# A change to a kernel

A Trainium2 kernel in Tile for eight cores. Each change is traced through the code before it is run; then its result is given, and at the end why.

## The inputs

From the reference program:

~~~python
D_MODEL = 1024
BATCH = 1
SEQ = 2048
DEPTH = 2
N_A_LAYERS = DEPTH // 2
N_B_LAYERS = DEPTH - N_A_LAYERS
CHUNK = 128
A_EXPAND = 2
A_WIDTH = A_EXPAND * D_MODEL
A_GROUPS = 16
A_GROUP_DIM = A_WIDTH // A_GROUPS
HEAD_DIM = 64
N_Q_HEADS = D_MODEL // HEAD_DIM
N_KV_HEADS = max(1, N_Q_HEADS // 8)
Q_PER_KV = N_Q_HEADS // N_KV_HEADS
B_WIDTH = N_Q_HEADS * HEAD_DIM
KV_WIDTH = N_KV_HEADS * HEAD_DIM
WINDOW = 128
ROPE_THETA = 10000.0
EPS = 1e-5
kernel_name = "yoco_gmlp_swa_sink_hybrid"
_drawn_inputs = setup_float32
def setup_float32(seed: int = 0) -> dict:
    key = jax.random.key(0)
    ks = jax.random.split(key, 20)
    f32 = jnp.float32
    nrm = lambda k, shp, sc: jax.random.normal(k, shp, f32) * sc
    return {
        "x": nrm(ks[0], (BATCH, SEQ, D_MODEL), 1.0),
        "a_norm_g": 1.0 + nrm(ks[1], (N_A_LAYERS, D_MODEL), 0.02),
        "a_w_in": nrm(ks[2], (N_A_LAYERS, D_MODEL, 3 * A_WIDTH), D_MODEL ** -0.5),
        "a_ln_g": 1.0 + nrm(ks[3], (N_A_LAYERS, A_WIDTH), 0.02),
        "a_ln_b": nrm(ks[4], (N_A_LAYERS, A_WIDTH), 0.02),
        "a_ws": nrm(ks[5], (N_A_LAYERS, A_GROUPS, CHUNK, CHUNK), 0.5 * CHUNK ** -0.5),
        "a_bs": 1.0 + nrm(ks[6], (N_A_LAYERS, A_GROUPS, CHUNK), 0.02),
        "a_w_out": nrm(ks[7], (N_A_LAYERS, A_WIDTH, D_MODEL), 0.5 * A_WIDTH ** -0.5),
        "kv_norm_g": 1.0 + nrm(ks[8], (D_MODEL,), 0.02),
        "w_kv": nrm(ks[9], (D_MODEL, 2 * KV_WIDTH), D_MODEL ** -0.5),
        "b_kv": nrm(ks[10], (2 * KV_WIDTH,), 0.02),
        "b_norm_g": 1.0 + nrm(ks[11], (N_B_LAYERS, D_MODEL), 0.02),
        "b_w_in": nrm(ks[12], (N_B_LAYERS, D_MODEL, 2 * B_WIDTH), D_MODEL ** -0.5),
        "b_bq": nrm(ks[13], (N_B_LAYERS, B_WIDTH), 0.02),
        "b_sinks": nrm(ks[14], (N_B_LAYERS, N_Q_HEADS), 1.0),
        "b_w_out": nrm(ks[15], (N_B_LAYERS, B_WIDTH, D_MODEL), B_WIDTH ** -0.5),
        "final_norm_g": 1.0 + nrm(ks[16], (D_MODEL,), 0.02),
    }
def setup_float32(seed=0):
    import zlib
    import numpy as np
    out = dict(_drawn_inputs(seed))
    spreads = {}
    factors = {'a_norm_g': 5.861,
     'a_ln_g': 8.0,
     'a_ln_b': 8.0,
     'a_bs': 8.0,
     'kv_norm_g': 8.0,
     'b_kv': 4.956,
     'b_norm_g': 8.0,
     'b_bq': 8.0,
     'b_sinks': 64.0,
     'final_norm_g': 8.179}
    for name, (base, spread) in spreads.items():
        noise = np.random.default_rng([zlib.crc32(name.encode()), seed]).standard_normal(out[name].shape)
        drawn = base * np.exp(spread * noise) if base else spread * noise
        out[name] = __import__('jax').numpy.asarray(drawn.astype(out[name].dtype))
    for name, factor in factors.items():
        out[name] = (out[name] * factor).astype(out[name].dtype)
    return out
def setup_inputs():
    return {k: jnp.asarray(v).astype(jnp.bfloat16) for k, v in setup_float32(0).items()}
~~~

## The kernel

This version passes the check below.

~~~python
import ml_dtypes
import numpy as np
from concourse import bass, mybir
from concourse.libnrt import PhysicalAddress, get_dma_mask_from_physical, logical_to_physical_core_id
BF = mybir.dt.bfloat16
F32 = mybir.dt.float32
ALU = mybir.AluOpType
ACT = mybir.ActivationFunctionType
AX = mybir.AxisListType
EPS = 1e-5
NEG = -1.0e30
def input_shard_spec():
    return {"x": (None, ("core_a", "core_b", "hbm"), None)}
def _tables():
    pos = np.arange(2048, dtype=np.float32)
    inv = (np.float32(10000.0) ** (-np.arange(0, 64, 2, dtype=np.float32) / np.float32(64))).astype(np.float32)
    ang = (pos[:, None] * inv[None, :]).astype(np.float32)
    cos, sin = np.cos(ang), np.sin(ang)
    t = np.concatenate([cos, cos, -sin, sin], axis=1).astype(np.float32)
    t = t.reshape(8, 2, 128, 128).transpose(0, 2, 1, 3).reshape(8, 128, 256)
    neg = np.zeros((8, 128, 1), np.float32)
    neg[0] = NEG / 64
    return np.ascontiguousarray(np.concatenate([t, neg], axis=2))
def _masks():
    p, f = np.arange(128)[:, None], np.arange(128)[None, :]
    mc, ml = (f >= p), (f <= p)
    m = np.concatenate([mc, ml], axis=1)
    return np.ascontiguousarray(m.astype(ml_dtypes.bfloat16))
def kernel(tc, ins, outs):
    with tc.manual_schedule(engines={mybir.EngineType.PE, mybir.EngineType.Activation, mybir.EngineType.DVE, mybir.EngineType.SP}):
        _kernel(tc, ins, outs)
def _kernel(tc, ins, outs):
    nc = tc.nc
    out = outs[0]
    table = nc.inline_tensor(_tables(), name="rope_table")
    eye_t = nc.inline_tensor(np.eye(128, dtype=ml_dtypes.bfloat16), name="eye_table")
    mask_t = nc.inline_tensor(_masks(), name="mask_table")
    with tc.tile_pool(name="const", bufs=1) as cp, tc.tile_pool(name="work", bufs=2) as wk, \
            tc.tile_pool(name="wts", bufs=13) as wp, \
            tc.tile_pool(name="ps", bufs=1, space=bass.MemoryType.PSUM) as pp:
        def bank(i, shape, dt=F32):
            return pp.tile(shape, dt, tag=f"b{i}", name=f"ps{i}")
        ident = cp.tile([128, 128], BF, name="ident")
        nc.scalar.dma_start(ident[:], eye_t[:, :])
        gla = cp.tile([8, 128], BF, name="gla")
        x = cp.tile([128, 2, 1024], BF, name="x")
        nc.sync.dma_start(x[:, 0, :], ins["x"][0, 0:128, :])
        nc.sync.dma_start(gla[:], ins["a_norm_g"][0].rearrange("(k p) -> k p", p=128))
        nc.sync.dma_start(x[:, 1, :], ins["x"][0, 128:256, :])
        wv = ins["a_w_in"][0].rearrange("(k p) n -> p k n", p=128)
        def wload(view, k0, n0, eng=nc.sync):
            t = wp.tile([128, 4, 512], BF, tag="w", name="w")
            eng.dma_start(t[:], view[:, k0:k0 + 4, n0:n0 + 512])
            return t
        def wload_rows(view, f0):
            t = wp.tile([128, 2, 1024], BF, tag="w", name="wr")
            nc.sync.dma_start(t[:], view[:, f0:f0 + 2, :])
            return t
        Wv = []
        for nb in range(2):
            Wv.append([wload(wv, k0, 2048 + nb * 512) for k0 in (0, 4)])
            if nb == 1:
                ws = cp.tile([128, 1, 2048], BF, name="ws", tag="T4a")
                nc.sync.dma_start_transpose(ws[:], ins["a_ws"][0].rearrange("g t s -> (g t) s"))
        masks = cp.tile([128, 256], BF, name="masks")
        mc4 = masks[:, 0:128].unsqueeze(1).to_broadcast([128, 4, 128])
        mc = masks[:, 0:128]
        gl = cp.tile([48, 128], BF, name="gl")
        nc.gpsimd.dma_start(gl[16:32, :], ins["a_ln_g"][0].rearrange("(k p) -> k p", p=128))
        nc.gpsimd.dma_start(gl[32:48, :], ins["a_ln_b"][0].rearrange("(k p) -> k p", p=128))
        nc.gpsimd.dma_start(gl[0:8, :], ins["b_norm_g"][0].rearrange("(k p) -> k p", p=128))
        nc.gpsimd.dma_start(gl[8:16, :], ins["kv_norm_g"][:].rearrange("(k p) -> k p", p=128))
        nc.gpsimd.dma_start(masks[:], mask_t[:, :])
        bqr = cp.tile([1, 1024], BF, name="bqr")
        nc.gpsimd.dma_start(bqr[:], ins["b_bq"][:])
        bkvr = cp.tile([1, 256], BF, name="bkvr")
        nc.gpsimd.dma_start(bkvr[:], ins["b_kv"][:].rearrange("(o n) -> o n", o=1))
        sk = cp.tile([128, 16], BF, name="sk")
        nc.gpsimd.dma_start(sk[:], ins["b_sinks"][0].partition_broadcast(128))
        tab = cp.tile([128, 257], F32, name="tab")
        pid = nc.gpsimd.partition_id()
        nc.gpsimd.dma_start(tab[:], table[bass.ds(pid, 1), :, :].rearrange("o p n -> (o p) n"))
        mhalf = cp.tile([128, 1], F32, name="mhalf")
        nc.vector.memset(mhalf[:], -0.5)
        ones = cp.tile([128, 512], BF, name="ones")
        nc.vector.memset(ones[:], 1.0)
        ones_f = cp.tile([128, 128], F32, name="ones_f")
        nc.vector.memset(ones_f[:], 1.0)
        warm = bank(7, [128, 512])
        act_table = cp.tile([128, 1], F32, name="act_table")
        nc.scalar.activation(act_table[:], mhalf[:], ACT.Silu)
        for _ in range(5):
            nc.tensor.matmul(warm[:], ones[:, 0:128], ones[:], start=True, stop=True)
        def pow_rs(dst, src, scale):
            t = wk.tile([128, 1], F32, tag="pw", name="pw")
            nc.vector.tensor_scalar(t[:], src, scale, EPS, ALU.mult, ALU.add)
            nc.gpsimd.tensor_tensor(dst, t[:], mhalf[:], ALU.pow)
        ga_ps = bank(6, [128, 8], BF)
        nc.tensor.transpose(ga_ps[:], gla[:], ident[0:8, 0:8])
        ag = cp.tile([128, 8], F32, name="ag")
        nc.vector.tensor_copy(ag[:], ga_ps[:])
        ident_f = cp.tile([128, 128], F32, name="ident_f")
        xT = cp.tile([128, 8, 256], BF, name="xT", tag="T4d")
        rx = cp.tile([128, 2], F32, name="rx")
        ssx = [wk.tile([128, 1], F32, tag="ss", name="ss") for c in range(2)]
        for c in range(2):
            junk = wk.tile([128, 1024], BF, tag="junk", name="junk", bufs=1)
            nc.scalar.activation(junk[:], x[:, c, :], ACT.Square, accum_out=ssx[c][:])
            for hh in range(2):
                tp = bank(c * 2 + hh, [128, 4, 128], BF)
                for k in range(4):
                    kk = hh * 4 + k
                    nc.tensor.transpose(tp[:, k, :], x[:, c, kk * 128:(kk + 1) * 128], ident[:])
                nc.vector.tensor_tensor(xT[:, hh * 4:hh * 4 + 4, c * 128:(c + 1) * 128], tp[:], ag[:, hh * 4:hh * 4 + 4].unsqueeze(2).to_broadcast([128, 4, 128]), ALU.mult)
        Wv += [[wload(wv, k0, 2048 + nb * 512, nc.scalar) for k0 in (0, 4)] for nb in (2, 3)]
        Wu, Wg = [], []
        for nb in range(4):
            Wg.append([wload(wv, k0, 4096 + nb * 512) for k0 in (0, 4)])
            Wu.append([wload(wv, k0, nb * 512) for k0 in (0, 4)])
            if nb == 0:
                bsb = cp.tile([128, 16, 128], BF, name="bsb", tag="gath1")
                nc.sync.dma_start(bsb[:].rearrange("p g t -> p (g t)"), ins["a_bs"][0].rearrange("g t -> (g t)").partition_broadcast(128))
        wov = ins["a_w_out"][0].rearrange("(k p) n -> p k n", p=128)
        Wo = [wload_rows(wov, f) for f in range(0, 16, 2)]
        wkv = cp.tile([128, 8, 256], BF, name="wkv")
        nc.sync.dma_start(wkv[:], ins["w_kv"][:].rearrange("(k p) n -> p k n", p=128))
        fg = cp.tile([128, 1024], BF, name="fg")
        nc.sync.dma_start(fg[:], ins["final_norm_g"][:].partition_broadcast(128))
        wbv = ins["b_w_in"][0].rearrange("(k p) n -> p k n", p=128)
        Wbq = [[wload(wbv, k0, nb * 512) for k0 in (0, 4)] for nb in range(2)]
        Wbg = [[wload(wbv, k0, 1024 + nb * 512) for k0 in (0, 4)] for nb in range(2)]
        wbo = ins["b_w_out"][0].rearrange("(k p) n -> p k n", p=128)
        Wbo = [wload_rows(wbo, f) for f in range(0, 8, 2)]
        vraw_ = cp.tile([128, 2, 2048], F32, name="vraw", tag="T16")
        vraw = [vraw_[:, c, :] for c in range(2)]
        vst = [cp.tile([128, 4, 6], F32, name=f"vst{c}") for c in range(2)]
        vh_ = cp.tile([128, 2, 2048], BF, name="vh", tag="T8b")
        vh = [vh_[:, c, :] for c in range(2)]
        wsT = cp.tile([128, 16, 128], BF, name="wsT", tag="T4b")
        Cc = cp.tile([128, 16, 128], F32, name="Cc", tag="T8a")
        rx2 = cp.tile([128, 2], F32, name="rx2")
        rb = cp.tile([128, 256], F32, name="rb")
        gt = cp.tile([128, 48], F32, name="gt")
        gt32 = cp.tile([128, 16], F32, name="gt32")
        def vblock(nb):
            pss = [bank(4 + c if nb == 0 else nb * 2 % 4 + c, [128, 512]) for c in range(2)]
            for kh in ((0, 8),) if nb else ((0, 4), (4, 8)):
                for c in range(2):
                    for k in range(*kh):
                        nc.tensor.matmul(pss[c][:], xT[:, k, c * 128:(c + 1) * 128], Wv[nb][k // 4][:, k % 4, :], start=(k == 0), stop=(k == 7))
            for c in range(2):
                nc.scalar.copy(vraw[c][:, nb * 512:(nb + 1) * 512], pss[c][:])
                nc.vector.bn_stats(vst[c][:, nb, :], pss[c][:])
        vblock(0)
        for c in range(2):
            pow_rs(rx[:, c:c + 1], ssx[c][:], 1.0 / 1024)
        nc.vector.tensor_copy(ident_f[:], ident[:])
        nc.vector.tensor_tensor(rx2[:], rx[:], rx[:], ALU.mult)
        dgs = []
        for c in range(2):
            dg = wk.tile([128, 128], F32, tag="dg", name="dg")
            nc.vector.tensor_scalar(dg[:], ident_f[:], rx[:, c:c + 1], None, ALU.mult)
            dgs.append(dg)
        vblock(1)
        rb_ps = bank(7, [128, 256])
        for c in range(2):
            nc.tensor.matmul(rb_ps[:, c * 128:(c + 1) * 128], ones_f[:], dgs[c][:], start=True, stop=True)
        nc.scalar.copy(rb[:], rb_ps[:])
        gt_ps = bank(6, [128, 48], BF)
        nc.tensor.transpose(gt_ps[:], gl[:], ident[0:48, 0:48])
        nc.vector.tensor_copy(gt[:], gt_ps[:])
        lng, lnb = gt[:, 16:32], gt[:, 32:48]
        nc.vector.tensor_scalar(gt32[:], gt[:, 0:16], 32.0, None, ALU.mult)
        bg, kvg = gt32[:, 0:8], gt32[:, 8:16]
        nc.vector.tensor_tensor(wsT[:], ws[:].rearrange("p o (g t) -> p (o g) t", g=16), mc.unsqueeze(1).to_broadcast([128, 16, 128]), ALU.mult)
        vblock(2)
        rss = {}
        def cc_mm(q):
            rs = bank(4 + q, [128, 4, 128])
            nc.tensor.matmul(rs[:].rearrange("p a b -> p (a b)"), ones[:, 0:128], wsT[:, q * 4:q * 4 + 4, :].rearrange("p a b -> p (a b)"), start=True, stop=True)
            rss[q] = rs
        def make_cc(q):
            for g in range(4):
                gi = q * 4 + g
                nc.scalar.activation(Cc[:, gi, :], rss[q][:, g, :], ACT.Copy, scale=lnb[:, gi:gi + 1])
            sl_ = slice(q * 4, q * 4 + 4)
            nc.gpsimd.tensor_tensor(Cc[:, sl_, :], Cc[:, sl_, :], bsb[:, sl_, :], ALU.add)
        vblock(3)
        for q in range(4):
            cc_mm(q)
        mv = cp.tile([128, 2, 2], F32, name="mv")
        for c in range(2):
            nc.vector.bn_aggr(mv[:, c, :], vst[c][:].rearrange("p a b -> p (a b)"))
        sv_ = cp.tile([128, 2], F32, name="sv_")
        nc.vector.tensor_tensor(sv_[:], mv[:, :, 1], rx2[:], ALU.mult)
        nc.vector.tensor_scalar(sv_[:], sv_[:], EPS, None, ALU.add)
        rv = cp.tile([128, 2], F32, name="rv")
        nc.gpsimd.tensor_tensor(rv[:], sv_[:], mhalf[:].to_broadcast([128, 2]), ALU.pow)
        sc_ = cp.tile([128, 2], F32, name="sc_")
        nm = cp.tile([128, 1], F32, name="nm")
        def make_vh():
            nc.vector.tensor_tensor(sc_[:], rv[:], rx[:], ALU.mult)
            nc.vector.tensor_scalar(nm[:], mv[:, 1, 0:1], sc_[:, 1:2], -1.0, ALU.mult, ALU.mult)
            nc.vector.tensor_scalar(vh[0][:], vraw[0][:], mv[:, 0, 0:1], sc_[:, 0:1], ALU.subtract, ALU.mult)
            nc.scalar.activation(vh[1][:], vraw[1][:], ACT.Identity, bias=nm[:], scale=sc_[:, 1:2])
        yT = cp.tile([128, 16, 256], BF, name="yT", tag="T8c")
        uss = {}
        LAG = 3
        for i in range(16 + LAG):
            if i < 16:
                nb, co = i // 4, (i % 4) * 128
                ps_u, ps_g = bank(i % 2, [128, 256]), bank(2 + i % 2, [128, 256])
                for k in range(8):
                    nc.tensor.matmul(ps_g[:], Wg[nb][k // 4][:, k % 4, co:co + 128], xT[:, k, :], start=(k == 0), stop=(k == 7))
                for k in range(8):
                    nc.tensor.matmul(ps_u[:], Wu[nb][k // 4][:, k % 4, co:co + 128], xT[:, k, :], start=(k == 0), stop=(k == 7))
                gs = wk.tile([128, 256], F32, tag="gs", name="gs")
                nc.vector.tensor_tensor(gs[:], ps_g[:], rb[:], ALU.mult)
                sl = wk.tile([128, 256], F32, tag="sl", name="sl")
                nc.scalar.activation(sl[:], gs[:], ACT.Silu)
                us = wk.tile([128, 256], F32, tag="us", name="us", bufs=4)
                nc.vector.tensor_tensor(us[:], ps_u[:], sl[:], ALU.mult)
                uss[i] = us
                if i == 0:
                    make_vh()
                if i < 4:
                    make_cc(i)
            m = i - LAG
            if m >= 0:
                ps_s = bank(4 + m % 4, [128, 256])
                for c in range(2):
                    nc.tensor.matmul(ps_s[:, c * 128:(c + 1) * 128], vh[c][:, m * 128:(m + 1) * 128], wsT[:, m, :], start=True, stop=True)
                s2 = wk.tile([128, 2, 128], F32, tag="s2", name="s2")
                nc.vector.scalar_tensor_tensor(s2[:], ps_s[:].rearrange("p (c t) -> p c t", c=2), lng[:, m:m + 1], Cc[:, m, :].unsqueeze(1).to_broadcast([128, 2, 128]), ALU.mult, ALU.add)
                s3 = wk.tile([128, 256], F32, tag="s3", name="s3", bufs=2)
                nc.gpsimd.tensor_tensor(s3[:], uss[m][:], rb[:], ALU.mult)
                nc.vector.tensor_tensor(yT[:, m, :], s2[:].rearrange("p c t -> p (c t)"), s3[:], ALU.mult)
        nc.scalar.activation(act_table[:], mhalf[:], ACT.Exp)
        mli = cp.tile([128, 128], mybir.dt.int32, name="mli")
        nc.vector.tensor_copy(mli[:], masks[:, 128:256])
        skn = cp.tile([128, 16], F32, name="skn")
        for n in range(2):
            for hf in range(2):
                nc.vector.tensor_scalar(skn[:, n * 8 + hf * 4:n * 8 + hf * 4 + 4], sk[:, n * 8:n * 8 + 8].rearrange("p (j h) -> p h j", h=2)[:, hf, :], -1.0, None, ALU.mult)
        khalo = [cp.tile([128, 256], BF, name=f"khalo{hf}") for hf in range(2)]
        for hf in range(2):
            rows = slice(64 - hf * 64, 128 - hf * 64)
            nc.vector.tensor_scalar(khalo[hf][rows, :], ones[rows, 0:256], tab[rows, 256:257], None, ALU.mult)
        fg32 = cp.tile([128, 1024], F32, name="fg32", tag="T4e")
        hres = [cp.tile([128, 1024], F32, name=f"hres{c}") for c in range(2)]
        hsp = cp.tile([128, 4, 1024], BF, name="hsp", tag="T8b")
        hhi, hlo = [hsp[:, c, :] for c in range(2)], [hsp[:, 2 + c, :] for c in range(2)]
        hTk_ = cp.tile([128, 2, 8, 128], BF, name="hTk", tag="T4a")
        hTb_ = cp.tile([128, 2, 8, 128], BF, name="hTb", tag="T4b")
        hTk, hTb = [hTk_[:, c] for c in range(2)], [hTb_[:, c] for c in range(2)]
        def rnorm32_part(n, ps, base, hr):
            ss = wk.tile([128, 1], F32, tag=f"ss{n}", name="ss")
            sl_ = slice(n * 512, n * 512 + 512)
            nc.vector.tensor_tensor(hr[:, sl_], ps[:], base[:, sl_], ALU.add)
            junk = wk.tile([128, 512], BF, tag="junk2", name="junk2")
            nc.scalar.activation(junk[:], hr[:, sl_], ACT.Square, accum_out=ss[:])
            return ss
        def rnorm32_end(dst, s_):
            t = wk.tile([128, 1], F32, tag="pw", name="pw")
            nc.vector.tensor_scalar(t[:], s_[0][:], s_[1][:], 1024 * EPS, ALU.add, ALU.add)
            nc.gpsimd.tensor_tensor(dst, t[:], mhalf[:], ALU.pow)
        def wa_mm(c, pss, f0, f1):
            for f in range(f0, f1):
                for n in range(2):
                    nc.tensor.matmul(pss[n][:], yT[:, f, c * 128:(c + 1) * 128], Wo[f // 2][:, f % 2, n * 512:(n + 1) * 512], start=(f == 0), stop=(f == 15))
        rhs_ = {}
        def hchain_a(c, pss):
            rhs_[c] = wk.tile([128, 1], F32, tag="rh", name="r")
            rnorm32_end(rhs_[c][:], [rnorm32_part(n, pss[n], x[:, c, :], hres[c]) for n in range(2)])
        def hchain_b(c):
            r = rhs_[c]
            for n in range(2):
                sl_ = slice(n * 512, n * 512 + 512)
                nc.scalar.activation(hhi[c][:, sl_], hres[c][:, sl_], ACT.Copy, scale=r[:])
                nc.vector.scalar_tensor_tensor(hlo[c][:, sl_], hres[c][:, sl_], r[:], hhi[c][:, sl_], ALU.mult, ALU.subtract)
        def transpose_h_pe(c):
            tps = []
            for q in range(2):
                tp = bank(q, [128, 4, 128])
                for k in range(4):
                    kk = (q * 4 + k) * 128
                    nc.tensor.matmul(tp[:, k, :], hhi[c][:, kk:kk + 128], ident[:], start=True, stop=False)
                    nc.tensor.matmul(tp[:, k, :], hlo[c][:, kk:kk + 128], ident[:], start=False, stop=True)
                tps.append(tp)
            return tps
        def hT_dve(dst, gn, tps, c, q):
            sl_ = slice(q * 4, q * 4 + 4)
            nc.vector.tensor_tensor(dst[c][:, sl_, :], tps[q][:], gn[:, sl_].unsqueeze(2).to_broadcast([128, 4, 128]), ALU.mult)
        def hTk_act(tps, c, q):
            for k in range(4):
                nc.scalar.activation(hTk[c][:, q * 4 + k, :], tps[q][:, k, :], ACT.Copy, scale=kvg[:, q * 4 + k:q * 4 + k + 1])
        kvb = [cp.tile([128, 384], BF, name=f"kvb{i}") for i in range(3)]
        def rope(dst_a, dst_b, ps, n, c):
            cosb = tab[:, c * 128:c * 128 + 64].unsqueeze(1).to_broadcast([128, n, 64])
            p3 = ps.rearrange("p (h d) -> p h d", d=64)
            b3 = dst_b.rearrange("p (h d) -> p h d", d=64)
            nc.vector.tensor_tensor(dst_a.rearrange("p (h d) -> p h d", d=64), p3, cosb, ALU.mult)
            for hf in range(2):
                s_ = tab[:, c * 128 + 64 + hf * 32:c * 128 + 96 + hf * 32].unsqueeze(1).to_broadcast([128, n, 32])
                nc.vector.tensor_tensor(b3[:, :, hf * 32:hf * 32 + 32], p3[:, :, (1 - hf) * 32:(2 - hf) * 32], s_, ALU.mult)
        krs = {}
        vf = [cp.tile([128, 128], F32, name=f"vf{c}") for c in range(2)]
        vd = [cp.tile([128, 128], BF, name=f"vd{c}") for c in range(2)]
        def v_diff(c):
            nc.gpsimd.tensor_tensor(vd[c][:], vf[c][:], kvb[c][:, 256:384], ALU.subtract)
        def kv_mm(c):
            ps = bank(2, [128, 256])
            for k in range(8):
                nc.tensor.matmul(ps[:], hTk[c][:, k, :], wkv[:, k, :], start=(k == 0), stop=False)
            nc.tensor.matmul(ps[:], ones[0:1, 0:128], bkvr[:], start=False, stop=True)
            nc.scalar.copy(kvb[1 + c][:, 256:384], ps[:, 128:256])
            nc.scalar.copy(vf[c][:], ps[:, 128:256])
            krs[c] = ps
        def k_rope(c):
            ps = krs[c]
            ra = wk.tile([128, 128], F32, tag="ka", name="ra")
            rb_ = wk.tile([128, 128], F32, tag="kb", name="rb_")
            rope(ra[:], rb_[:], ps[:, 0:128], 2, c)
            kr = wk.tile([128, 2, 2, 64], BF, tag="kr", name="kr")
            for d in range(2):
                nc.vector.tensor_tensor(kr[:, :, d, :], ra[:].rearrange("p (h d) -> p h d", d=64), rb_[:].rearrange("p (h d) -> p h d", d=64), ALU.add)
            krs[c] = kr
        def k_tr(c):
            tp = bank(3, [128, 2, 128], BF)
            for h in range(2):
                nc.tensor.transpose(tp[:, h, :], krs[c][:, h, :, :].rearrange("p a b -> p (a b)"), ident[:])
            nc.scalar.copy(kvb[1 + c][:, 0:256], tp[:].rearrange("p a b -> p (a b)"))
        sg_ = cp.tile([128, 2, 1024], F32, name="sg", tag="T8a")
        sg = [sg_[:, c] for c in range(2)]
        gps = {}
        def gate_parts(c, n):
            ps = bank(6 + n, [128, 512])
            gps[c, n] = ps
            for k in range(8):
                yield nc.tensor.matmul(ps[:], hTb[c][:, k, :], Wbg[n][k // 4][:, k % 4, :], start=(k == 0), stop=(k == 7))
            if (c, n) != (0, 1):
                gate_tanh(c, n)
        def gate_tanh(c, n):
            nc.scalar.activation(sg[c][:, n * 512:(n + 1) * 512], gps[c, n][:], ACT.Tanh, scale=0.5)
        def gate_end(c, n):
            sl_ = slice(n * 512, n * 512 + 512)
            nc.vector.scalar_tensor_tensor(sg[c][:, sl_], sg[c][:, sl_], 1.0, gps[c, n][:], ALU.add, ALU.mult)
        qT_ = cp.tile([128, 4, 4, 128], BF, name="qT", tag="T4c")
        qT = [[qT_[:, 2 * c + n] for n in range(2)] for c in range(2)]
        qrs = {}
        def q_parts(c, n, bk):
            ps = bank(bk, [128, 512])
            qrs[c, n] = ps
            for k in range(8):
                yield nc.tensor.matmul(ps[:], hTb[c][:, k, :], Wbq[n][k // 4][:, k % 4, :], start=(k == 0), stop=False)
            yield nc.tensor.matmul(ps[:], ones[0:1, 0:128], bqr[:, n * 512:(n + 1) * 512], start=False, stop=True)
        def q_mm(*args):
            for _ in q_parts(*args):
                pass
        def q_rope(c, n):
            ps = qrs[c, n]
            a = wk.tile([128, 512], F32, tag="qa", name="qa")
            b = wk.tile([128, 512], F32, tag="qb", name="qb")
            rope(a[:], b[:], ps[:], 8, c)
            qr = wk.tile([128, 512], BF, tag="qr", name="qr")
            nc.gpsimd.tensor_tensor(qr[:], a[:], b[:], ALU.add)
            qrs[c, n] = qr
        def q_tr(c, n, bk, evac=nc.scalar.copy):
            tp = bank(bk, [128, 4, 128], BF)
            for j in range(4):
                nc.tensor.transpose(tp[:, j, :], qrs[c, n][:, j * 128:(j + 1) * 128], ident[:])
            if c == 1:
                evac(qT[c][n][:], tp[:])
            else:
                for hf in range(2):
                    rows = slice(hf * 64, hf * 64 + 64)
                    evac(qT0[hf][n][rows], tp[rows])
        yy = cp.tile([128, 4, 1024], BF, name="yy", tag="T8c")
        yB = [yy[:, c] for c in range(2)]
        qT0 = [qT[0], [yy[:, 2, n * 512:(n + 1) * 512].rearrange("p (j t) -> p j t", j=4) for n in range(2)]]
        nc.gpsimd.memset(qT_[64:128, 0:2], 1.0)
        nc.gpsimd.memset(yy[0:64, 2], 1.0)
        units = [(c, n, hf) for c in (1, 0) for n in range(2) for hf in range(2)]
        st = {}
        def hs(t, n, hf):
            return t[:, n * 512:(n + 1) * 512].rearrange("p (j h d) -> p h j d", h=2, d=64)[:, hf, :, :]
        def scores(u):
            c, n, hf = units[u]
            prev, cur = kvb[c], kvb[c + 1]
            rows = slice(hf * 64, hf * 64 + 64)
            b0 = u % 2 * 2
            pps, cps = bank(b0, [128, 4, 128]), bank(b0 + 1, [128, 4, 128])
            for j in range(4):
                if c == 0:
                    nc.tensor.matmul(pps[:, j, :], qT0[hf][n][:, j, :], khalo[hf][:, n * 128:(n + 1) * 128], start=True, stop=True)
                else:
                    nc.tensor.matmul(pps[:, j, :], qT[c][n][rows, j, :], prev[rows, n * 128:(n + 1) * 128], start=True, stop=True)
            qc = qT[1][n] if c else qT0[hf][n]
            for j in range(4):
                nc.tensor.matmul(cps[:, j, :], qc[rows, j, :], cur[rows, n * 128:(n + 1) * 128], start=True, stop=True)
            st[u] = dict(pps=pps, cps=cps)
        def select(u):
            s = st[u]
            nc.vector.copy_predicated(s["pps"][:], mli[:].unsqueeze(1).to_broadcast([128, 4, 128]), s["cps"][:])
        def rowmax(u):
            s = st[u]
            s["mx"] = wk.tile([128, 4], F32, tag="mx", name="mx")
            nc.vector.reduce_max(s["mx"][:], s["pps"][:], AX.X)
        def negmax(u):
            c, n, hf = units[u]
            s = st[u]
            s0 = n * 8 + hf * 4
            nb = wk.tile([128, 4], F32, tag="nb", name="nb")
            nc.vector.scalar_tensor_tensor(nb[:], s["mx"][:], -0.125, skn[:, s0:s0 + 4], ALU.mult, ALU.min)
            es = wk.tile([128, 4], F32, tag="es", name="es")
            nc.gpsimd.tensor_tensor(es[:], nb[:], skn[:, s0:s0 + 4], ALU.subtract)
            s["nb"], s["es"] = nb, es
        def exps(u):
            c, n, hf = units[u]
            s = st[u]
            P = wk.tile([128, 4, 128], BF, tag="P", name="P")
            dn = wk.tile([128, 4], F32, tag="dn", name="dn")
            for j in range(4):
                nc.scalar.activation(P[:, j, :], s["pps"][:, j, :], ACT.Exp, bias=s["nb"][:, j:j + 1], scale=0.125, accum_out=dn[:, j:j + 1])
            nc.scalar.activation(s["es"][:], s["es"][:], ACT.Exp)
            den = wk.tile([128, 4], F32, tag="den", name="den")
            nc.gpsimd.tensor_tensor(den[:], dn[:], s["es"][:], ALU.add)
            s["P"], s["den"] = P, den
        def p_tr(u, bk=4, evac=nc.scalar.copy):
            c, n, hf = units[u]
            s = st[u]
            tp = bank(bk, [128, 4, 128], BF)
            for j in range(4):
                nc.tensor.transpose(tp[:, j, :], s["P"][:, j, :], ident[:])
            pr = wk.tile([128, 4, 128], BF, tag="pr", name="pr")
            evac(pr[:], tp[:])
            s["pr"] = pr
        def recip(u):
            c, n, hf = units[u]
            s = st[u]
            den = s["den"]
            nc.vector.reciprocal(den[:], den[:])
            sd = wk.tile([128, 4, 64], F32, tag="sd", name="sd")
            nc.gpsimd.tensor_tensor(sd[:], hs(sg[c], n, hf), den[:].unsqueeze(2).to_broadcast([128, 4, 64]), ALU.mult)
            s["sd"] = sd
        def pmask(u):
            s = st[u]
            pr = s["pr"]
            pTc = wk.tile([128, 4, 128], BF, tag="pTc", name="pTc")
            nc.vector.tensor_tensor(pTc[:], pr[:], mc4, ALU.mult)
            s["pTc"] = pTc
        def pv(u, bk=5):
            c, n, hf = units[u]
            s = st[u]
            vp = kvb[c][:, 256 + n * 64:256 + n * 64 + 64]
            vc = vd[c][:, n * 64:n * 64 + 64]
            o = bank(bk, [128, 4, 64])
            for j in range(4):
                nc.tensor.matmul(o[:, j, :], s["pr"][:, j, :], vp, start=True, stop=False)
                nc.tensor.matmul(o[:, j, :], s["pTc"][:, j, :], vc, start=False, stop=True)
            s["o"] = o
        def y_out(u):
            c, n, hf = units[u]
            s = st[u]
            nc.vector.scalar_tensor_tensor(hs(yB[c], n, hf), s["o"][:], 0.5, s["sd"][:], ALU.mult, ALU.mult)
        yBT = [yy[:, 2 + c].rearrange("p (k r) -> p k r", k=8) for c in range(2)]
        fo_ = cp.tile([128, 2, 1024], BF, name="fo", tag="T4d")
        fo = [fo_[:, c] for c in range(2)]
        def y_tr(c, ns, bk, evac=nc.scalar.copy):
            tp = bank(bk, [128, 4 * len(ns), 128], BF)
            for k in range(4 * len(ns)):
                kk = (ns[0] * 4 + k) * 128
                nc.tensor.transpose(tp[:, k, :], yB[c][:, kk:kk + 128], ident[:])
            evac(yBT[c][:, ns[0] * 4:ns[0] * 4 + 4 * len(ns), :], tp[:])
        def wb_parts(c, n, ps, k0, k1):
            for k in range(k0, k1):
                yield nc.tensor.matmul(ps[:], yBT[c][:, k, :], Wbo[k // 2][:, k % 2, n * 512:(n + 1) * 512], start=(k == 0), stop=(k == 7))
        def wb_mm(*args):
            for _ in wb_parts(*args):
                pass
        fin = {}
        def final_part(c, i, ps, lo, w):
            if i == 0:
                fin[c] = [wk.tile([128, 1024], F32, tag="h2", name="h2", bufs=1), wk.tile([128, 1], F32, tag="rh", name="r"), []]
            h2, r, sums = fin[c]
            nc.vector.tensor_tensor(h2[:, lo:lo + w], ps, hres[c][:, lo:lo + w], ALU.add)
        def final_sq(c, i, lo, w, dve=False):
            h2, r, sums = fin[c]
            ss = wk.tile([128, 1], F32, tag=f"ss{i}", name="ss")
            junk = wk.tile([128, 512], BF, tag="junk2", name="junk2")
            if dve:
                nc.vector.scalar_tensor_tensor(junk[:, 0:w], h2[:, lo:lo + w], 1.0, h2[:, lo:lo + w], ALU.mult, ALU.mult, accum_out=ss[:])
            else:
                nc.scalar.activation(junk[:, 0:w], h2[:, lo:lo + w], ACT.Square, accum_out=ss[:])
            sums.append(ss)
        def final_eps(c):
            s0 = fin[c][2][0]
            nc.vector.tensor_scalar(s0[:], s0[:], 1024 * EPS, None, ALU.add)
        def final_r(c):
            h2, r, sums = fin[c]
            if len(sums) == 2:
                rnorm32_end(r[:], sums)
            else:
                t = wk.tile([128, 1], F32, tag="pw", name="pw")
                nc.vector.tensor_scalar(t[:], sums[2][:], sums[1][:], sums[0][:], ALU.add, ALU.add)
                nc.gpsimd.tensor_tensor(r[:], t[:], mhalf[:], ALU.pow)
        h2gs = {}
        def final_gain(c):
            h2g = wk.tile([128, 512], F32, tag="h2g", name="h2g", bufs=1)
            nc.gpsimd.tensor_tensor(h2g[:], fin[c][0][:, 0:512], fg32[:, 0:512], ALU.mult)
            h2gs[c] = h2g
        def final_b(c):
            h2, r, _ = fin[c]
            if c in h2gs:
                nc.scalar.activation(fo[c][:, 0:512], h2gs[c][:], ACT.Copy, scale=r[:])
            for n in range(1 if c in h2gs else 0, 2):
                sl_ = slice(n * 512, n * 512 + 512)
                nc.vector.scalar_tensor_tensor(fo[c][:, sl_], h2[:, sl_], r[:], fg32[:, sl_], ALU.mult, ALU.mult)
        gath = [cp.tile([128, 8, 1024], BF, name=f"gath{c}", tag=["T16", "gath1"][c]) for c in range(2)]
        with tc.collective(replica_groups=[list(range(8))], shared_outs=[kvb[0][:], gath[0][:], gath[1][:]], sems=10) as cc:
            def send_halo():
                for arm in tc.SwitchCoreId([mybir.EngineType.Pool], n=512):
                    rank = arm.logical % 8
                    nxt = logical_to_physical_core_id(arm.logical - rank + (rank + 1) % 8, arm.node_id_4)
                    pa = PhysicalAddress.from_phys(nxt, node_id=arm.node_id_4)
                    mask = get_dma_mask_from_physical(arm.pa.phys, nxt)
                    cc.remote_dma(kvb[0][:], kvb[2][:], remote_sem=cc.sems[0], pid=pa.pnc, routing_id=pa.rid, dma_engine_mask=mask)
                    prv = logical_to_physical_core_id(arm.logical - rank + (rank + 7) % 8, arm.node_id_4)
                    cc.wait_inc(cc.sems[0], bin(get_dma_mask_from_physical(prv, arm.pa.phys)).count("1"), acquire=[kvb[0][:]])
            def store(c, parts, local):
                for arm in tc.SwitchCoreId([mybir.EngineType.Pool, mybir.EngineType.SP], n=512):
                    rank = arm.logical % 8
                    dstc = logical_to_physical_core_id(arm.logical - rank, arm.node_id_4)
                    if rank == 0:
                        nc.sync.dma_start(out[0, c * 128:(c + 1) * 128, :], fo[c][:])
                        tot = 0
                        for r in range(1, 8):
                            sp = logical_to_physical_core_id(arm.logical + r, arm.node_id_4)
                            tot += bin(get_dma_mask_from_physical(sp, dstc)).count("1")
                        dv = out[0].rearrange("(r c p) n -> c p r n", r=8, c=2)[c]
                        for s, n0, n1 in parts:
                            cc.wait_inc(cc.sems[s], tot, acquire=[gath[c][:, :, n0:n1]])
                            nc.sync.dma_start(dv[:, 1:8, n0:n1], gath[c][:, 1:8, n0:n1])
                    else:
                        pa = PhysicalAddress.from_phys(dstc, node_id=arm.node_id_4)
                        mask = get_dma_mask_from_physical(arm.pa.phys, dstc)
                        for s, n0, n1 in parts:
                            cc.remote_dma(gath[c][:, rank, n0:n1], fo[c][:, n0:n1], remote_sem=cc.sems[s], pid=pa.pnc, routing_id=pa.rid, dma_engine_mask=mask, local_sem=local)
                        if c == 0:
                            cc.wait_inc(local, 8 * bin(mask).count("1"), acquire_for_writing=[fo_[:]], block_collective=True)
            def ps2(b0):
                return [bank(b0 + n, [128, 512]) for n in range(2)]
            p1 = [bank(0, [128, 512]), bank(2, [128, 512])]
            wa_mm(1, p1, 0, 16)
            nc.scalar.activation(fg32[:], fg[:], ACT.Copy, scale=32.0)
            hchain_a(1, p1)
            hchain_b(1)
            p0 = ps2(4)
            wa_mm(0, p0, 0, 13)
            tps = transpose_h_pe(1)
            for q in range(2):
                hT_dve(hTb, bg, tps, 1, q)
                hTk_act(tps, 1, q)
            wa_mm(0, p0, 13, 16)
            hchain_a(0, p0)
            q_mm(1, 0, 6)
            q_rope(1, 0)
            kv_mm(1)
            hchain_b(0)
            k_rope(1)
            q_mm(1, 1, 5)
            tps = transpose_h_pe(0)
            hT_dve(hTk, kvg, tps, 0, 0)
            hTk_act(tps, 0, 1)
            q_rope(1, 1)
            q_tr(1, 0, 4)
            k_tr(1)
            send_halo()
            queue = [gate_parts(1, 0), gate_parts(1, 1), q_parts(0, 0, 6), q_parts(0, 1, 4), gate_parts(0, 0), gate_parts(0, 1)]
            def fill(count):
                for _ in range(count):
                    while queue:
                        try:
                            next(queue[0])
                            break
                        except StopIteration:
                            queue.pop(0)
            def fill_end():
                for _ in queue.pop(0):
                    pass
            fill(4)
            kv_mm(0)
            hT_dve(hTb, bg, tps, 0, 0)
            k_rope(0)
            hT_dve(hTb, bg, tps, 0, 1)
            v_diff(1)
            v_diff(0)
            fill_end()
            fill(4)
            k_tr(0)
            gate_end(1, 0)
            fill(2)
            scores(0)
            scores(1)
            select(0)
            select(1)
            rowmax(0)
            negmax(0)
            rowmax(1)
            negmax(1)
            fill_end()
            q_tr(1, 1, 5)
            exps(0)
            exps(1)
            fill_end()
            gate_end(1, 1)
            q_rope(0, 0)
            wbp = {}
            def wb1(n, k0):
                if k0 == 0:
                    wbp[1, n] = bank(6 if n == 0 else 1, [128, 512])
                wb_mm(1, n, wbp[1, n], k0, k0 + 4)
            V = nc.vector.tensor_copy
            for a in range(2, 7):
                if a == 2:
                    fill(2)
                scores(a)
                p_tr(a - 2, {2: 5, 3: 7}.get(a, 4))
                if a == 6:
                    wb1(0, 0)
                if a == 5:
                    fill(1)
                    y_tr(1, (0,), 6)
                if a >= 3:
                    pv(a - 3)
                select(a)
                recip(a - 2)
                rowmax(a)
                if a >= 3:
                    y_out(a - 3)
                negmax(a)
                pmask(a - 2)
                exps(a)
                if a == 2:
                    fill_end()
                    for hf in range(2):
                        rows = slice(hf * 64, hf * 64 + 64)
                        nc.gpsimd.tensor_copy(khalo[hf][rows, :], kvb[0][rows, 0:256])
                    q_tr(0, 0, 5, V)
                elif a == 3:
                    fill_end()
                    q_rope(0, 1)
                elif a == 4:
                    fill(6)
                    q_tr(0, 1, 5)
                    gate_end(0, 0)
                elif a == 5:
                    fill_end()
            scores(7)
            gate_tanh(0, 1)
            select(7)
            y_tr(1, (1,), 4, V)
            p_tr(5, 5)
            rowmax(7)
            negmax(7)
            exps(7)
            pv(4, 4)
            recip(5)
            gate_end(0, 1)
            p_tr(6, 0, V)
            wb1(0, 4)
            y_out(4)
            pmask(5)
            pmask(6)
            recip(6)
            wb1(1, 0)
            p_tr(7)
            pv(5)
            recip(7)
            final_part(1, 0, wbp[1, 0][:], 0, 512)
            final_sq(1, 0, 0, 512)
            y_out(5)
            wb1(1, 4)
            y_tr(0, (0,), 5)
            pv(6, 3)
            pmask(7)
            final_part(1, 1, wbp[1, 1][:], 512, 512)
            final_sq(1, 1, 512, 512, True)
            final_r(1)
            pv(7, 2)
            y_out(6)
            wbp[0] = [bank(0, [128, 512]), bank(1, [128, 256]), bank(4, [128, 256])]
            def wb_quarter(q, k0, k1):
                ps = wbp[0][1 + q][:]
                for k in range(k0, k1):
                    nc.tensor.matmul(ps, yBT[0][:, k, :], Wbo[k // 2][:, k % 2, 512 + q * 256:768 + q * 256], start=(k == 0), stop=(k == 7))
                return ps
            wb_mm(0, 0, wbp[0][0], 0, 4)
            y_out(7)
            final_b(1)
            y_tr(0, (1,), 3)
            for q in range(2):
                wb_quarter(q, 0, 4)
            store(1, [(1 + q, q * 256, q * 256 + 256) for q in range(4)], cc.sems[9])
            wb_mm(0, 0, wbp[0][0], 4, 8)
            final_part(0, 0, wbp[0][0][:], 0, 512)
            final_sq(0, 0, 0, 512)
            final_gain(0)
            for q in range(2):
                final_part(0, 1 + q, wb_quarter(q, 4, 8), 512 + q * 256, 256)
                if q == 1:
                    final_eps(0)
                final_sq(0, 1 + q, 512 + q * 256, 256, q == 1)
            final_r(0)
            final_b(0)
            store(0, [(5 + q, q * 256, q * 256 + 256) for q in range(4)], cc.sems[9])
~~~

## The check

Each version is built for the chip and then run in the instruction-level simulator with its race detector on. The run must end, and the outputs must be finite and agree with the reference within bounds. A version can fail by a data race, a semaphore race, a deadlock, NaN or inf, wrong values, a read of memory that it has not written, or a refusal by the build. The simulator fills memory that was never written with NaN and refuses most reads of bytes that still belong to an earlier tile. Tile gives a tile its slot at its first write; tiles of one tag take their slots in the order in which the code first writes them, while other ready work may be reordered; a deadlock over slots is found when the kernel is built.

## Change 1, to the kernel above

~~~diff
--- before.py
+++ after.py
@@ -439,9 +439,8 @@
             c, n, hf = units[u]
             s = st[u]
             den = s["den"]
-            nc.vector.reciprocal(den[:], den[:])
             sd = wk.tile([128, 4, 64], F32, tag="sd", name="sd")
-            nc.gpsimd.tensor_tensor(sd[:], hs(sg[c], n, hf), den[:].unsqueeze(2).to_broadcast([128, 4, 64]), ALU.mult)
+            nc.gpsimd.tensor_tensor(sd[:], hs(sg[c], n, hf), den[:].unsqueeze(2).to_broadcast([128, 4, 64]), ALU.divide)
             s["sd"] = sd
         def pmask(u):
             s = st[u]
~~~

### Trace

1. The diff has one hunk, inside `recip(u)`. It deletes `nc.vector.reciprocal(den[:], den[:])`, a DVE in-place pass over `den` [128,4] F32, tag `den`, two slots. It changes the op of the `sd` instruction on GpSimd from `ALU.mult` to `ALU.divide`. Operands, shapes, tag `sd` and PSUM are untouched.

2. Arithmetic. Before: den = 1/den, then sd = sg · den. After: sd = sg / den. The operand order is `hs(sg[c], n, hf)` first and the broadcast `den` second. Could the quotient be inverted? With out = in0 op in1, as `gpsimd.tensor_tensor(dst, t[:], mhalf[:], ALU.pow)` needs for t to the power -0.5, the result is sg/den. The order is right.

3. Does anything else need the reciprocal form of `den`? Its uses are `s["P"], s["den"] = P, den` in `exps` and `den = s["den"]` in `recip`. `pv`, `pmask` and `y_out` read `pr`, `pTc`, `o` and `sd`. No other reader is left with an uninverted value.

4. Can the divisor be zero or non-finite? `nb = min(-0.125*mx, skn)`, where `skn` is the negated sink. The exponents are 0.125·score + nb and nb − skn, the latter being sink + nb. All are at most about 0, and whichever side sets the minimum has exponent about 0, so the sum is about 1 or more, up to rounding. It is at most 257. Large sinks (factor 64) make one term vanish, not the sum. No zero divisor appears.

5. Who writes `den` before the read? `nc.gpsimd.tensor_tensor(den[:], dn[:], s["es"][:], ALU.add)` writes all [128,4]. The removed DVE instruction used to sit between that Pool write and the Pool read, bringing cross-engine waits in both directions. What orders the pair now? The Trainium skill warns that Pool instructions are no barrier between Q7 cores. Here partition p is written and read by the same core, since core k serves 16k..16k+15, and Tile records the read-after-write on the `den` tile and generates the needed semaphores. The pair is ordered by that tracked dependency.

6. Slots for `den`. Trip a=2: `recip(0)` precedes `exps(2)`, which takes den(0)'s slot. Trip a=6: `recip(4)` precedes `exps(6)`. Tail: `exps(7)` is written before `recip(5)`, and den(7) takes the slot of den(5). Does this now deadlock on Pool? Pool is absent from the `manual_schedule` engine set, so ready Pool work may move ahead. sd(5) needs den(5), sg[0] columns 0:512 from `gate_end(0, 0)` at a=4, and the `sd` slot of unit 3, freed by `y_out(3)` at a=6. None of these needs den(7). The old version also needed sd(5) to run before den(7) on Pool; the new one has only lost its DVE link. No cycle is added.

7. DVE order after removal. At a=5 the DVE sequence becomes select(5), rowmax(5), y_out(2), and so on. `y_out` waits on `sd` from Pool and on `o` from PE. sd(2) was issued at a=4, and its inputs are sg[1] from `gate_end(1, 1)` and den(2), both from earlier instructions. In the tail `recip(7)` comes before `y_out(7)`, with sg[0] columns 512:1024 finished by `gate_end(0, 1)`. The wait moves from DVE to Pool and stays acyclic.

8. Legality of the new op. Both inputs and the output are F32 in SBUF: `sg` is tag T8a, `den` and `sd` come from `wk`. GpSimd's ban on PSUM is not touched. The zero-step broadcast view is the one already carried by the multiply. Is divide accepted for a two-tensor Pool instruction? Pool's tensor_tensor is a software loop on Q7 cores per the Trainium skill, which does not list its accepted ops. The code shows add, subtract, mult and the costlier `pow`. No printed line rejects divide, and none confirms it; this remains the residual risk.

9. Precision: one F32 division replaces a reciprocal and a product; the difference is a few rounding units, far below the bf16 rounding of `yB`.

10. Forecast: ordering, slots and values all close. The riskiest new access is the direct Pool read of Pool-written `den`, closed by Tile's dependency on that tile and the same-core partition mapping. What stays open is a build refusal of `ALU.divide` on Pool; a pass is the likelier outcome.

Verdict before the run: it passes the check (chance of passing: 71 in 100).

### Result

The version was refused by the build.

~~~text
AssertionError: tensor_tensor on nc.gpsimd: divide with in0 dt.float32, in1 dt.float32 and out dt.float32 has no Pool-engine datapath: with a floating-point out the Pool engine runs only pow, or add, subtract and mult on floating-point inputs (neuron-cc: NCC_IBIR766 "the Pool engine only supports pow/add/subtract/mult for float TensorTensor", or NCC_IXCG966 / NCC_IXCG083 when in0 is a 32- or 64-bit integer); use nc.vector.tensor_tensor
~~~

## Trying a fix

The message names a Pool `tensor_tensor` divide with in0, in1 and out float32. That is the changed `sd` line in `recip(u)`: `sg`, `den` and `sd` are all F32. For floating-point output, Pool admits only pow, or add, subtract and mult. Step 8 left this open. Every other `nc.gpsimd.tensor_tensor` uses those four ops. A repair must supply 1/den without the removed DVE pass: den to the power -1 on Pool, then the old multiply. The message's hint, the DVE, would put sd(7) in the ordered DVE stream. Tag `sd` has two slots, so sd(7) needs `y_out(5)` finished, but `recip(7)` is written before `y_out(5)`, which would then wait behind it. Staying on Pool avoids that cycle.

~~~diff
--- before.py
+++ after.py
@@ -83,4 +83,6 @@
         mhalf = cp.tile([128, 1], F32, name="mhalf")
         nc.vector.memset(mhalf[:], -0.5)
+        mone = cp.tile([128, 1], F32, name="mone")
+        nc.vector.memset(mone[:], -1.0)
         ones = cp.tile([128, 512], BF, name="ones")
         nc.vector.memset(ones[:], 1.0)
@@ -441,5 +443,6 @@
             den = s["den"]
             sd = wk.tile([128, 4, 64], F32, tag="sd", name="sd")
-            nc.gpsimd.tensor_tensor(sd[:], hs(sg[c], n, hf), den[:].unsqueeze(2).to_broadcast([128, 4, 64]), ALU.divide)
+            nc.gpsimd.tensor_tensor(den[:], den[:], mone[:].to_broadcast([128, 4]), ALU.pow)
+            nc.gpsimd.tensor_tensor(sd[:], hs(sg[c], n, hf), den[:].unsqueeze(2).to_broadcast([128, 4, 64]), ALU.mult)
             s["sd"] = sd
         def pmask(u):
~~~

Pow and mult are both on the message's list, and `rv` already uses pow with a broadcast exponent. `den` lies between about 1 and 257, so the power is finite. Both Pool accesses start at partition 0, and Tile tracks the in-place chain; its slot order is that of the passing version. `mone` adds 4 bytes per partition, padded to 32, to roughly 204 KiB of about 208. Space and Pool scheduling are the small remaining risks. Chance of passing: 92 in 100.

The patched version passed the check.

The pass confirms that Pool's pow builds here, that `mone` fits and that the values hold; nothing was run on a chip. The patch cures the fault and keeps `recip(u)` off DVE, but gives up the single divide: Pool takes one more instruction in each of the eight calls of `recip(u)`, and DVE one early memset. "A repair must supply 1/den without the removed DVE pass" is too strong: putting back `nc.vector.reciprocal` and the Pool multiply, as before the change, is another cure.

## Why change 1 failed

The deciding rule comes from the build's message: on Pool, a `tensor_tensor` with a floating-point output has a short list of ops, and division is not on it. Before the change these lines kept to the list: `nc.vector.reciprocal` inverted `den` on DVE, and Pool only multiplied. The failing version was never run, so its order and values were not tested.

On a chip. The build refuses this version, so no program exists and nothing reaches a chip.

The trace in hindsight. Step 8 found the right place and the right question, "Is divide accepted for a two-tensor Pool instruction?", then left it as "the residual risk". It leaned on the Q7 cores being a software loop and on `pow` being costlier, though cost says nothing about which ops exist. Step 10 accordingly weighed a pass as likelier.

The printed code gave a hint, though no proof: its Pool `tensor_tensor` calls use only add, subtract, mult and pow, while the division is split into `nc.vector.reciprocal` and a Pool multiply. `ALU.divide` occurs nowhere in the passing kernel. The patched version takes the inversion from that same set, as a power of -1.

Step 4's bound of 257, repeated in the try's forecast, is looser than the code gives: `copy_predicated` merges the two blocks into `pps`, so each row sums 128 exponentials and the sink, about 129 at most. The conclusion stands. Step 5 stated the core map for start partition 0; `den` does start there, so it holds.

To carry over. When an edit changes the ALU op of a floating-point `nc.gpsimd.tensor_tensor`, check the new op against pow, add, subtract and mult before tracing order or values; `divide` is refused there.
